# A change to a kernel

A Trainium2 kernel in raw Bass. Each change is traced through the code before it is run; then its result is given, and at the end why.

## The inputs

From the reference program:

~~~python
D_MODEL = 1024
BATCH = 1
SEQ = 256
DEPTH = 1
N_MEM = 256
SSD_EXPAND = 2
D_INNER = SSD_EXPAND * D_MODEL
SSD_HEAD_DIM = 64
SSD_HEADS = D_INNER // SSD_HEAD_DIM
SSD_GROUPS = 4
SSD_STATE = 128
CONV_WIDTH = 4
SSD_CHUNK = 128
XBC_DIM = D_INNER + 2 * SSD_GROUPS * SSD_STATE
MLA_HEADS = 16
QK_NOPE_DIM = 64
QK_ROPE_DIM = 32
QK_HEAD_DIM = QK_NOPE_DIM + QK_ROPE_DIM
V_HEAD_DIM = 64
Q_LORA_RANK = 384
KV_LORA_RANK = 256
ROPE_THETA = 10000.0
Q_BLOCK = 128
XA_HEADS = 4
XA_HEAD_DIM = D_MODEL // XA_HEADS
N_EXPERT_GROUPS = 4
EXPERTS_PER_GROUP = 8
N_EXPERTS = N_EXPERT_GROUPS * EXPERTS_PER_GROUP
TOP_K = 2
D_EXPERT = 256
RMS_EPS = 1e-6
IN_SPLITS = (D_INNER, XBC_DIM, SSD_HEADS, Q_LORA_RANK, KV_LORA_RANK, QK_ROPE_DIM, D_MODEL, D_MODEL)
IN_PROJ_DIM = D_INNER + XBC_DIM + SSD_HEADS + Q_LORA_RANK + KV_LORA_RANK + QK_ROPE_DIM + 2 * D_MODEL
PLE_DIM = 256
MIX_WIDTH = D_MODEL
HG_WIDTH = D_MODEL // 2
HG_HEADS = 4
HG_DK = HG_WIDTH // HG_HEADS
HG_CHUNK = 64
def setup_inputs(seed=0):
    out = dict(first_inputs(seed))
    for name, value in second_inputs(seed + 1).items():
        if name != "x":
            out[name + "_2"] = value
    return out
def setup_inputs(seed=0):
    import zlib
    import numpy as np
    out = dict(_drawn_inputs(seed))
    spreads = {}
    factors = {'ssd_norm': 3.183,
     'q_a_norm': 8.0,
     'kv_a_norm': 4.364,
     'norm_xattn': 5.792,
     'norm_mem': 3.575,
     'b_router_group': 22.523,
     'b_router_expert': 25.839,
     'hg_out_norm_2': 2.814,
     'norm_moe': 6.75,
     'sb_out_norm_2': 2.807}
    for name, (base, spread) in spreads.items():
        noise = np.random.default_rng([zlib.crc32(name.encode()), seed]).standard_normal(out[name].shape)
        drawn = base * np.exp(spread * noise) if base else spread * noise
        out[name] = jnp.asarray(drawn.astype(out[name].dtype))
    for name, factor in factors.items():
        out[name] = (out[name] * factor).astype(out[name].dtype)
    return out
~~~

## The kernel

This version passes the check below. Parts that the changes do not touch are left out, as marked.

~~~python
import numpy as np
import concourse.bass as bass
from concourse import mybir
F32 = mybir.dt.float32
F32R = mybir.dt.float32r
I32 = mybir.dt.int32
U8 = mybir.dt.uint8
ALU = mybir.AluOpType
ACT = mybir.ActivationFunctionType
AX = mybir.AxisListType
KB = 1024
NEG = -1.0e30
EPS = 1e-6
NRAW = 4
NSPL = 3
PIECE = 2048
CAP = 64
def flat(x):
    if x is None:
        return []
    if isinstance(x, list):
        return [t for y in x for t in flat(y)]
    return [x]
class Prog:
    ENGINES = ("pe", "act", "dve", "pool", "sp")
    def __init__(self, part):
        self.part = part
        self.q = {e: [] for e in self.ENGINES}
        self.held = {e: [] for e in self.ENGINES}
        self.end = {}
        self.count = {}
        self.table = self.TABLES[ACT.Ln if part in ("start", "end") else ACT.Silu]
        self.tables = {0: self.table}
    TABLES = {ACT.Ln: "natural_log_exp_and_others", ACT.Exp: "natural_log_exp_and_others",
              ACT.Silu: "silu_and_others", ACT.Sigmoid: "sigmoid_and_others", ACT.Sin: "silu_and_others"}
    def put(self, e, fn, after, chain=True):
        waits = flat(after) + self.held[e]
        self.held[e] = []
        if chain and e in ("act", "dve", "pool") and e in self.end:
            waits.append((e, self.end[e], self.part))
        self.end[e] = len(self.q[e])
        self.q[e].append((fn, waits, None))
        return e, len(self.q[e]) - 1, self.part
    def dma(self, out, in_, sem, after=None, eng="sp"):
        waits = flat(after) + self.held[eng]
        self.held[eng] = []
        self.count[sem] = self.count.get(sem, 0) + 16
        self.q[eng].append((lambda e: e.dma_start(out, in_), waits, sem))
        return "dma", sem, self.count[sem]
    def last(self):
        return [(e, self.end[e], self.part) for e in ("pe", "act", "dve", "pool") if e in self.end]
    def barrier(self):
        for e in ("pe", "act", "dve", "pool"):
            self.held[e] += [t for t in self.last() if t[0] != e]
    def act(self, out, in_, func, after=None, chain=True, **kw):
        table = self.TABLES.get(func, self.table)
        if table != self.table:
            self.table = self.tables[len(self.q["act"])] = table
        return self.put("act", lambda e: e.activation(out, in_, func, **kw), after, chain)
    def tt(self, out, a, b, op, after=None, chain=True):
        return self.put("dve", lambda e: e.tensor_tensor(out, a, b, op), after, chain)
    def ts(self, out, a, s1, s2, op0, op1=None, after=None):
        if op1 is None:
            return self.put("dve", lambda e: e.tensor_scalar(out, a, s1, None, op0), after)
        return self.put("dve", lambda e: e.tensor_scalar(out, a, s1, s2, op0, op1), after)
    def stt(self, out, a, s, b, op0, op1, after=None):
        return self.put("dve", lambda e: e.scalar_tensor_tensor(out=out, in0=a, scalar=s, in1=b, op0=op0, op1=op1), after)
    def red(self, out, a, op, after=None):
        return self.put("dve", lambda e: e.tensor_reduce(out, a, AX.X, op), after)
    def copy(self, out, a, after=None):
        return self.put("dve", lambda e: e.tensor_copy(out, a), after)
    def mm(self, out, lhsT, rhs, start=True, stop=True, after=None, loose=False):
        return self.put("pe", lambda e: e.matmul(out, lhsT, rhs, start=start, stop=stop, skip_group_check=loose), after)
    def tr(self, out, in_, ident, after=None):
        return self.put("pe", lambda e: e.transpose(out, in_, ident), after)
    def emit(self, nc, sems):
        need = {e: set() for e in self.ENGINES}
        plans = {}
        for e in self.ENGINES:
# ... lines 80 to 99 left out
            plans[e] = plan
        for e, n, _ in self.last():
            need[e].add(n)
        value = {}
# ... lines 104 to 108 left out
        def run(e, eng):
            for i, (fn, todo, sem) in enumerate(plans[e]):
# ... lines 111 to 120 left out
                elif i in need[e]:
                    ins.then_inc(sems[e + self.part], 1)
            for key, n, _ in self.last():
                eng.wait_ge(sems[key + self.part], value[key][n])
        return run
class Weights:
    def __init__(self, P, raw, hi, lo, seq):
        self.P, self.raw, self.hi, self.lo, self.seq = P, raw, hi, lo, seq
        self.base, self.slots = 0, len(hi)
        self.rec = []
        self.nload = self.nsplit = self.i = 0
        self.limit = len(seq) if seq is not None else 0
        self.split_tok, self.load_tok, self.free_tok = {}, {}, {}
    def _load(self, j):
        views, n = self.seq[j][:2]
        s = j % NRAW
        tok = None
        for off, a, b, v in views:
            dst = self.raw[s][:, off:off + a * b].rearrange("p (a b) -> p a b", a=a) if len(views) == 1 else None
            if dst is None:
                tot = sum(x[2] for x in views)
                dst = self.raw[s][:, 0:a * tot].rearrange("p (a b) -> p a b", a=a)[:, :, off:off + b]
            tok = self.P.dma(dst, v, f"w{s}", after=self.split_tok.get(j - NRAW))
        self.load_tok[j] = tok
    def _split(self, j):
        n, maps = self.seq[j][1:]
        s, d = j % NRAW, (j - self.base) % self.slots
        raw, hi, lo = self.raw[s], self.hi[d], self.lo[d]
        for dst, src in maps or [(lambda x: x[:, 0:n], lambda x: x[:, 0:n])]:
            t = self.P.act(dst(hi), src(raw), ACT.Copy, after=[self.load_tok[j], self.free_tok.get(j - self.slots)], chain=False)
            self.split_tok[j] = self.P.tt(dst(lo), src(raw), dst(hi).bitcast(F32), ALU.subtract,
                                          after=[t, self.load_tok[j], self.free_tok.get(j - self.slots)], chain=False)
    def preload(self):
        while self.nload < NRAW:
            self._load(self.nload)
            self.nload += 1
    def ahead(self):
        while self.nsplit < self.limit and self.nsplit < self.i + self.slots and \
                (self.nsplit < self.slots or self.nsplit - self.slots in self.free_tok):
            while self.nload < len(self.seq) and self.nload <= self.nsplit:
                self._load(self.nload)
                self.nload += 1
            self._split(self.nsplit)
            self.nsplit += 1
        while self.nload < len(self.seq) and self.nload - NRAW < self.nsplit:
            self._load(self.nload)
            self.nload += 1
# ... lines 168 to 189 left out
    def free(self, i, tok):
        self.free_tok[i] = tok
    def state(self):
        return self.nload, self.nsplit, self.i, dict(self.load_tok)
    def enter(self, P, state, limit, hi, lo):
        self.P, self.limit = P, limit
        self.nload, self.nsplit, self.i, load = state
        self.hi, self.lo, self.base, self.slots = hi, lo, self.i, len(hi)
        self.load_tok = dict(load)
        self.split_tok = {j: None for j in range(self.nsplit)}
        self.free_tok = {j: None for j in range(self.i)}
class Banks:
    def __init__(self, P, banks):
        self.P, self.banks, self.i = P, banks, 0
        self.tok = [None] * len(banks)
    def get(self, among=None):
        among = among or range(len(self.banks))
        among = list(among)
        b = among[self.i % len(among)]
        self.i += 1
        t, self.tok[b] = self.tok[b], None
        return b, self.banks[b], t
    def free(self, b, tok):
        self.tok[b] = flat(tok)
NCONST = 8
def constants():
# ... lines 216 to 233 left out
    for i in range(7):
        L = 2 << i
        same = (p[:, None] // L) == (p[None, :] // L)
        masks[:, i, :] = same & ((p[:, None] % L) < L // 2) & ((p[None, :] % L) >= L // 2)
    reset = np.tile((np.arange(1024) % 64 != 0).astype(np.float32)[None, :], (128, 1))
    slots = np.concatenate([np.tile(np.arange(256, dtype=np.float32)[None, :], (128, 1)),
                            (128 * np.arange(16)[None, :] + p[:, None]).astype(np.float32)], axis=1)
    return {"c_slots": slots, "c_mat": cst, "c_masks": masks.reshape(128, 7 * 128), "c_reset": reset}
def program(nc, I, out, parts, mem, seq, bounds, taps=None):
    P = parts["start"]
    W = Weights(P, mem["raw"], mem["hi"][:NSPL], mem["lo"][:NSPL], seq)
    W.limit = bounds[0]
    B = Banks(P, mem["ps"])
    ends = []
    def enter(name, state, limit, count, more=0):
        nonlocal P
        P = parts[name]
        P.count = dict(count)
        W.enter(P, state, limit, mem["hi"][:NSPL + more], mem["lo"][:NSPL + more])
        B.P = P
        B.tok = [None] * len(B.banks)
        busy[0] = None
    def tap(name, ap, after):
        if taps is not None:
            t = P.dma(taps[name], ap, "taps", after=after)
            for e in ("pe", "act", "dve"):
                P.held[e].append(t)
    def kp(v, kt):
        return v.rearrange("(k p) n -> p k n", p=128)
# ... lines 263 to 270 left out
    R = mem["R"]
# ... lines 272 to 316 left out
    def split(h, l, src, after):
        t = P.act(h, src, ACT.Copy, after=after)
        return P.tt(l, src, h.bitcast(F32), ALU.subtract, after=[t] + flat(after))
    busy = [None]
    def norm_steps(res, src, nt, D, gain, dst, after, ng=1):
        n, half = ng * nt, nt // 2 if nt % 4 == 0 else 0
        t = P.act(T8[:, 0:n, :], src[:, 0:n, :], ACT.Square, after=[after, busy[0]])
        for k in range(n):
            t_hg = P.act(T8b[:, k, :], src[:, k, :], ACT.Copy, after=[t_vec], scale=gain[:, k:k + 1])
        v = T8[:, 0:n, :].rearrange("p (g k) n -> p g k n", g=ng)
        if half:
            t = P.tt(v[:, :, 0:half, :], v[:, :, 0:half, :], v[:, :, half:nt, :], ALU.add, after=[t])
        yield
        b, ps, tf = B.get()
        m = half or nt
        for k in range(m):
            tm = P.mm(ps[:, 0:256 * ng], ones[:, :], v[:, :, k, :], k == 0, k == m - 1, after=[t, tf, t_ones])
        r = mem["rs"][:, 0:256 * ng]
        t = P.act(r, ps[:, 0:256 * ng], ACT.Ln, after=[tm, t_eps, busy[0]], scale=1.0 / D, bias=epsc)
        B.free(b, t)
        t = P.act(r, r, ACT.Exp, scale=-0.5)
        yield
        cuts = list(range(0, n, nt)) if ng > 1 else [0, n // 2] if n % 4 == 0 else [0]
        for k0, k1 in zip(cuts, cuts[1:] + [n]):
            g = k0 // nt
            t2 = P.tt(dst[:, k0:k1, :], T8b[:, k0:k1, :], r[:, 256 * g:256 * g + 256].unsqueeze(1).broadcast_to([128, k1 - k0, 256]),
                      ALU.mult, after=[t, t_hg])
            res.append((k0, k1, t2))
        busy[0] = t2
    def norm(*args):
        res = []
        finish(norm_steps(res, *args))
        return res
    class Ready(list):
        pass
    def norm_split_steps(ready, src, nt, D, gain, h, l, after, ng=1):
        res = []
        yield from norm_steps(res, src, nt, D, gain, T8b, after, ng)
        for k0, k1, t in res:
            busy[0] = split(h[:, k0:k1, :], l[:, k0:k1, :], T8b[:, k0:k1, :], [t])
            ready += [busy[0]] * (k1 - k0)
    def norm_split(*args):
        ready = Ready()
        finish(norm_split_steps(ready, *args))
        return ready
    def triple(ps, h, l, xh, xl, kt, first, last, after, k0=0, loose=False, hl=None):
        tiles = next((x for x in after if isinstance(x, Ready) and len(x) == kt), None)
        after = [x for x in after if x is not tiles]
        for k in range(kt):
            st, sp = first and k == 0, last and k == kt - 1
            t = tiles[k] if tiles else None
            P.mm(ps, h(k), xh(k), st, False, after=[after, t], loose=loose)
            P.mm(ps, h(k), xl(k), False, False, loose=loose)
            t = P.mm(ps, l(k), xh(k), False, sp, loose=loose)
        return t
    side = []
    def advance():
        if side:
            try:
                next(side[0])
            except StopIteration:
                side.pop(0)
    def finish(gen=None):
        if gen is not None:
            for _ in gen:
                pass
        while gen is None and side:
            advance()
    def linear(w, c0, ncol, xh, xl, kt, ready, evac, k_cols=256):
        for c in range(c0, c0 + ncol, k_cols):
            h, l, tw, i = W.next([(0, kt, k_cols, kp(w, kt)[:, :, c:c + k_cols])])
            b, ps, tf = B.get()
            nt = k_cols // 128
            for j in range(nt):
                t = triple(ps[:, 256 * j:256 * j + 256], lambda k: h[:, k, 128 * j:128 * j + 128],
                           lambda k: l[:, k, 128 * j:128 * j + 128], lambda k: xh[:, k, :], lambda k: xl[:, k, :],
                           kt, True, True, [tw, tf, ready])
            W.free(i, t)
            B.free(b, evac((c - c0) // 128, nt, ps[:, 0:256 * nt].rearrange("p (t n) -> p t n", t=nt), t))
            advance()
    def linear_tok(w, c0, ncol, xh, xl, kt, ready, evac):
        for c in range(c0, c0 + ncol, 256):
            h, l, tw, i = W.next([(0, kt, 256, kp(w, kt)[:, :, c:c + 256])])
            b, ps, tf = B.get()
            for j in range(2):
                t = triple(ps[:, 256 * j:256 * j + 256], lambda k: xh[:, k, 128 * j:128 * j + 128],
                           lambda k: xl[:, k, 128 * j:128 * j + 128], lambda k: h[:, k, :], lambda k: l[:, k, :],
                           kt, True, True, [tw, tf, ready])
            W.free(i, t)
            B.free(b, evac(c - c0, ps[:, :].rearrange("p (t n) -> p t n", t=2), t))
            advance()
    def transposes(dst, srcs, after):
        toks = []
        for g in range(0, len(srcs), 4):
            b, ps, tf = B.get()
            n = min(4, len(srcs) - g)
            for j in range(n):
                t = P.tr(ps[:, 128 * j:128 * j + 128], srcs[g + j], ident, after=[after, tf, t_id])
            t = P.copy(dst(g, n), ps[:, 0:128 * n].rearrange("p (a n) -> p a n", a=n), after=[t])
            B.free(b, t)
            toks.append(t)
        return toks[-1]
# ... lines 419 to 441 left out
    dtT, acT = R("dtT", [128, 256], F32, 20 * KB), R("acT", [128, 256], F32, 21 * KB)
    dtk = R("dtk", [128, 2, 2, 32], F32, 22 * KB)
    qa, ckv, kpe = R("qa", [128, 3, 256], F32, 10 * KB), R("ckv", [128, 2, 256], F32, 13 * KB), R("kpe", [128, 256], F32, 15 * KB)
    P.barrier()
    rep4 = [(lambda x: x[:, 0:1024].rearrange("p (k c d) -> p k c d", k=8, c=4),
             lambda x: x[:, 0:256].rearrange("p (k d) -> p k d", k=8).unsqueeze(2).broadcast_to([128, 8, 4, 32]))]
    h, l, tw, i = W.next([(0, 8, 32, kp(w_in, 8)[:, :, 5120:5152])], rep4, 1024)
    b, ps, tf = B.get()
# ... lines 450 to 452 left out
    s1, s2, s3 = T8[:, 4, :], T8[:, 5, :], T8[:, 6, :]
    t = P.ts(s1, ps[:, 0:256], dtb, None, ALU.add, after=[t, t_c])
    B.free(b, t)
    t = P.act(s2, s1, ACT.Abs, after=[t])
    t = P.act(s2, s2, ACT.Exp, after=[t], scale=-1.0)
    t = P.act(s3, s2, ACT.Ln, scale=1.0, bias=1.0)
    t_dt = P.stt(dtT[:, :], s1, 0.0, s3, ALU.max, ALU.add, after=[t])
    t = P.act(small[:, 3:4], alog, ACT.Exp, after=[t_c])
    t = P.ts(s1, dtT[:, :], small[:, 3:4], -1.0, ALU.mult, ALU.mult, after=[t])
    for c in range(2):
        t_ac = P.put("dve", lambda e, c=c: e.tensor_tensor_scan(
            acT[:, 128 * c:128 * c + 128], ones[:, 0:128], s1[:, 128 * c:128 * c + 128], 0.0, ALU.mult, ALU.add), [t_ones])
    dest = [(qa, 0), (qa, 1), (qa, 2), (ckv, 0), (ckv, 1)]
    def ev_lora(f, n, ps, t, base):
        for j in range(n):
            d, k = dest[base + j]
            t = P.copy(d[:, k, :], ps[:, j, :], after=[t])
        return t
# ... lines 471 to 483 left out
    for j, src in enumerate((dtT, acT)):
        for c in range(2):
            n = 2 * j + c
            t = P.tr(ps[:, 128 * n:128 * n + 128], src[:, 128 * c:128 * c + 128], ident, after=[tf, t_dt, t_ac])
    t_dtk = P.copy(dtk[:, :, :, :], ps[:, :].rearrange("p (a c n) -> p a c n", a=2, c=2)[:, :, :, 0:32], after=[t])
    B.free(b, t_dtk)
    tap("dtT", dtT[:, :], t_dtk)
    tap("acT", acT[:, :], t_dtk)
    for j in range(2):
        t_dsk = P.copy(dsk[64 * j:64 * j + 64, :],
# ... lines 494 to 496 left out
    t = P.copy(tmp, posi[:, :], after=[t_c, t_u])
    t = P.ts(ang, tmp, invf, None, ALU.mult)
    TWO = 2.0 * np.pi
    C1 = 6.28125
# ... lines 501 to 503 left out
    MAGIC = 12582912.0
    for i, shift in ((0, np.pi / 2), (1, 0.0)):
        P.ts(nn, ang, 1.0 / TWO, shift / TWO, ALU.mult, ALU.add)
        P.ts(nn, nn, MAGIC, MAGIC, ALU.add, ALU.subtract)
        P.stt(tmp, nn, -C1, ang, ALU.mult, ALU.add)
        P.stt(tmp, nn, -C2, tmp, ALU.mult, ALU.add)
        P.stt(tmp, nn, -C3, tmp, ALU.mult, ALU.add)
        P.ts(tmp, tmp, float(np.float32(shift)), None, ALU.add)
        P.ts(tmp, tmp, float(np.float32(3.1415925)), float(np.float32(-3.1415925)), ALU.min, ALU.max)
        t = P.copy(cs[:, i, :], tmp)
    t_cs = P.act(cs[:, :, :], cs[:, :, :], ACT.Sin, after=[t])
    tap("cs", cs[:, :, :], t_cs)
    BT, CT = R("BT", [128, 4, 256], F32, 0), R("CT", [128, 4, 256], F32, 4 * KB)
    xs = R("xs", [128, 16, 256], F32, 24 * KB)
    xdt = R("xdt", [128, 2, 2048], F32, 40 * KB)
    Btok = R("Btok", [128, 4, 128], F32, 8 * KB)
    cw, cb = col["conv_w"], col["conv_b"]
# ... lines 521 to 523 left out
    def ev_conv(ch, n, ps, t, put):
        toks = []
        for j in range(n):
            c = ch + j
            s = slot[0] % 4
            slot[0] += 1
            a = acc[:, s, :]
            t1 = P.act(a, ps[:, j, :], ACT.Identity, after=[t, t_vec, acc_tok[s]],
                       scale=cw[:, 72 + c:73 + c], bias=cb[:, c:c + 1])
            for k in range(3):
                sh = 3 - k
                t1 = P.stt(a[:, sh:256], ps[:, j, 0:256 - sh], cw[:, 24 * k + c:24 * k + c + 1], a[:, sh:256],
                           ALU.mult, ALU.add, after=[t1])
            t2 = P.act(put(c), a, ACT.Silu, after=[t1])
            acc_tok[s] = t2
            toks.append(t1)
        last_silu[0] = t2
        return toks
    last_silu = [None]
    linear(w_in, 4096, 1024, xh, xl, 8, t_u,
           lambda f, n, ps, t: ev_conv(16 + f, n, ps, t, lambda c: BT[:, c - 16, :] if c < 20 else CT[:, c - 20, :]))
    t_bc = last_silu[0]
    linear(w_in, 2048, 2048, xh, xl, 8, t_u, lambda f, n, ps, t: ev_conv(f, n, ps, t, lambda c: xs[:, c, :]))
    t_xs = last_silu[0]
    tap("BT", BT[:, :, :], t_bc)
    tap("xs", xs[:, :, :], t_xs)
    b, ps, tf = B.get()
    for g in range(4):
        t = P.tr(ps[:, 128 * g:128 * g + 128], BT[:, g, 0:128], ident, after=[t_bc, tf])
    t_btok = P.copy(Btok[:, :, :], ps[:, :].rearrange("p (a n) -> p a n", a=4), after=[t])
    B.free(b, t_btok)
    for c in range(2):
        for g in range(4):
            b, ps, tf = B.get()
            for j in range(4):
                t = P.tr(ps[:, 128 * j:128 * j + 128], xs[:, 4 * g + j, 128 * c:128 * c + 128], ident, after=[t_xs, tf])
            t_xdt = P.tt(xdt[:, c, 512 * g:512 * g + 512].rearrange("p (h d) -> p h d", d=64),
                         ps[:, :].rearrange("p (h d) -> p h d", d=64),
                         dtk[:, 0, c, 8 * g:8 * g + 8].unsqueeze(2).broadcast_to([128, 8, 64]), ALU.mult, after=[t, t_dtk])
            B.free(b, t_xdt)
    acb = R("acb", [128, 8, 256], F32, 56 * KB)
    M = R("M", [128, 2, 8, 128], F32, 64 * KB)
    CE = R("CE", [128, 8, 128], F32, 72 * KB)
    xw = R("xw", [128, 512], F32, 16 * KB)
    S0 = R("S0", [128, 512], F32, 18 * KB)
    dte = R("dte", [128, 8], F32, 23 * KB)
    CB = R("CB", [128, 2, 128], F32, 20 * KB)
    below = R("below", [128, 128], F32, 23 * KB + 512)
    P.ts(below[:, :], n_sl, 0.0, None, ALU.is_equal, after=[t_c])
    def ssd_steps():
        t_y = t_pe = None
        for g in range(4):
            for q in range(4):
                b, ps, tf = B.get()
                for j in range(2):
                    hd = 8 * g + 2 * q + j
                    t = P.mm(ps[:, 256 * j:256 * j + 256], ident[0:32, hd:hd + 1].broadcast_to([32, 128]), acT[0:32, :],
                             after=[t_ac, tf])
                t_acb = P.act(acb[:, 2 * q:2 * q + 2, :], ps[:, :].rearrange("p (a n) -> p a n", a=2), ACT.Copy,
                              after=[t, t_y])
                B.free(b, t_acb)
            b, ps, tf = B.get()
            for c in range(2):
                t = P.mm(ps[:, 128 * c:128 * c + 128], BT[:, g, 128 * c:128 * c + 128], CT[:, g, 128 * c:128 * c + 128],
                         after=[t_bc, tf])
            t_cb = P.tt(CB[:, :, :], ps[:, 0:256].rearrange("p (c n) -> p c n", c=2),
                        below[:, :].unsqueeze(1).broadcast_to([128, 2, 128]), ALU.mult, after=[t])
            B.free(b, t_cb)
            t = P.tt(dte[:, :], acb[:, :, 127], dtk[:, 1, 0, 8 * g:8 * g + 8], ALU.subtract, after=[t_acb, t_dtk])
            t_dte = P.act(dte[:, :], dte[:, :], ACT.Exp, after=[t])
            t_ce = P.act(CE[:, :, :], acb[:, :, 128:256], ACT.Exp, after=[t_pe])
            for c in range(2):
                for hl in range(8):
                    t_m = P.ts(M[:, c, hl, :], acb[:, hl, 128 * c:128 * c + 128], dtk[:, 1, c, 8 * g + hl:8 * g + hl + 1], 0.0,
                               ALU.subtract, ALU.min, after=[t_pe])
                P.act(M[:, c, :, :], M[:, c, :, :], ACT.Exp, after=[t_m])
                if c == 0:
                    t_xw = P.tt(xw[:, :].rearrange("p (h d) -> p h d", d=64),
                                xdt[:, 0, 512 * g:512 * g + 512].rearrange("p (h d) -> p h d", d=64),
                                dte[:, :].unsqueeze(2).broadcast_to([128, 8, 64]), ALU.mult, after=[t_dte, t_pe])
                    t_me0 = P.last()
            t_me = [t_me0, P.last()]
            for c in range(2):
                t_m = P.tt(M[:, c, :, :], M[:, c, :, :], CB[:, c, :].unsqueeze(1).broadcast_to([128, 8, 128]),
                           ALU.mult, after=[t_me[c]])
            t_ce = P.tt(CE[:, :, :], CE[:, :, :], CT[:, g, 128:256].unsqueeze(1).broadcast_to([128, 8, 128]), ALU.mult,
                        after=[t_ce, t_bc])
            yield
            b, ps, tf = B.get()
            t = P.mm(ps[:, :], Btok[:, g, :], xw[:, :], after=[t_xw, t_btok, tf])
            t_s0 = P.copy(S0[:, :], ps[:, :], after=[t, t_pe])
            B.free(b, t_s0)
            for q in range(4):
                b, ps, tf = B.get()
                for j in range(2):
                    hl = 2 * q + j
                    hd = 8 * g + hl
                    o = 64 * j
                    P.mm(ps[o:o + 64, 0:128], xdt[:, 0, 64 * hd:64 * hd + 64], M[:, 0, hl, :], after=[t_m, t_xdt, tf])
                    P.mm(ps[o:o + 64, 128:256], xdt[:, 1, 64 * hd:64 * hd + 64], M[:, 1, hl, :], True, False)
                    t_pe = P.mm(ps[o:o + 64, 128:256], S0[:, 64 * hl:64 * hl + 64], CE[:, hl, :], False, True,
                                after=[t_s0, t_ce])
                i = 4 * g + q
                t_y = P.stt(xs[:, i, :], xs[:, i, :], dsk[:, i:i + 1], ps[:, 0:256], ALU.mult, ALU.add, after=[t_pe, t_dsk])
                B.free(b, t_y)
            yield
        t_ys[0] = t_y
    t_sz = [None]
    def ev_z(f, n, ps, t):
        t_sz[0] = P.act((T8, T8b)[f // 8][:, f % 8:f % 8 + n, :], ps, ACT.Copy, after=[t, last_acc])
        return t_sz[0]
    t_ys = [None]
    last_acc = P.last()
    side.append(ssd_steps())
    advance()
    linear(w_in, 0, 2048, xh, xl, 8, t_u, ev_z)
    finish()
    YAh, YAl = R("YAh", [128, 16, 256], F32R, 40 * KB), R("YAl", [128, 16, 256], F32R, 56 * KB)
    t_ya = Ready()
    def ya_steps():
        t_z = []
        for g in range(2):
            sz = (T8, T8b)[g]
            t_z.append(P.act(sz[:, :, :], sz[:, :, :], ACT.Silu, after=[t_sz[0]]))
        for g in range(2):
            t = P.tt(xs[:, 8 * g:8 * g + 8, :], xs[:, 8 * g:8 * g + 8, :], (T8, T8b)[g][:, :, :], ALU.mult, after=[t_z[g], t_ys[0]])
        for g in range(0, 16, 8):
            yield from norm_split_steps(t_ya, xs[:, g:g + 8, :], 4, 512, col["ssd_norm"][:, g:g + 8],
                                        YAh[:, g:g + 8, :], YAl[:, g:g + 8, :], [t], 2)
    side.append(ya_steps())
    advance()
    G = R("G", [128, 8, 256], F32, 0)
    t_g = [None]
    def ev_gate(f, n, ps, t):
        t_g[0] = P.act(G[:, f:f + n, :], ps, ACT.Copy, after=[t, t_ys[0]])
        return t_g[0]
    linear(w_in, 5824, 1024, xh, xl, 8, t_u, ev_gate)
    def ev_ssd(f, n, ps, t):
        t_g[0] = P.tt(G[:, f:f + n, :], G[:, f:f + n, :], ps, ALU.mult, after=[t, t_g0])
        return t_g[0]
    finish()
    t_g0 = P.act(G[:, :, :], G[:, :, :], ACT.Sigmoid)
    linear(I["w_ssd_out"][0], 0, 1024, YAh, YAl, 16, t_ya, ev_ssd, k_cols=128)
    tap("G", G[:, :, :], t_g[0])
    t_gs = t_g[0]
    P.barrier()
    XCh, XCl = R("XCh", [128, 5, 256], F32R, 16 * KB), R("XCl", [128, 5, 256], F32R, 21 * KB)
    t1 = norm_split(qa, 3, 384, col["q_a_norm"], XCh[:, 0:3, :], XCl[:, 0:3, :], [t_lora])
    t_xc = norm_split(ckv, 2, 256, col["kv_a_norm"], XCh[:, 3:5, :], XCl[:, 3:5, :], [t_lora])
    qn, qp = R("qn", [128, 8, 256], F32, 26 * KB), R("qp", [128, 4, 256], F32, 34 * KB)
    kn, V = (R("kn", [128, 8, 256], F32, 38 * KB), T8b), R("V", [128, 2, 1024], F32, 46 * KB)
# ... lines 675 to 729 left out
    for hl in range(4):
# ... lines 731 to 740 left out
    SC = 96.0 ** -0.5
    t_pv = t_ptr = None
    nqk4 = n_qk.unsqueeze(1).broadcast_to([128, 4, 128])
    for g in range(4):
        b0, p0, f0 = B.get()
        bs = [B.get() for _ in range(2)]
        for hl in range(4):
# ... lines 748 to 755 left out
            t1 = P.mm(d1, qP[:, 128:256], kP[:, :], False, True)
        ta = P.stt(Pm0[:, :, :], p0[:, :].rearrange("p (a n) -> p a n", a=4), SC, nqk4, ALU.mult, ALU.add, after=[t0, t_ptr])
        B.free(b0, ta)
        for j in range(2):
            bb, pp, _ = bs[j]
            v = pp[:, :].rearrange("p (a n) -> p a n", a=2)
            P.ts(Pm1[:, 2 * j:2 * j + 2, 0:128], v[:, :, 0:128], SC, None, ALU.mult, after=[t1, t_ptr])
            ta = P.stt(Pm1[:, 2 * j:2 * j + 2, 128:256], v[:, :, 128:256], SC,
                       n_qk.unsqueeze(1).broadcast_to([128, 2, 128]), ALU.mult, ALU.add)
            B.free(bb, ta)
        P.red(sm[:, 0:4], Pm0[:, :, :], ALU.max)
        P.red(sm[:, 4:8], Pm1[:, :, :], ALU.max)
        t = P.ts(sm[:, 8:16], sm[:, 0:8], -1.0, None, ALU.mult)
        for hl in range(4):
            P.act(Pm0[:, hl, :], Pm0[:, hl, :], ACT.Exp, after=[t], bias=sm[:, 8 + hl:9 + hl], accum_out=sm[:, 16 + hl:17 + hl])
            t2 = P.act(Pm1[:, hl, :], Pm1[:, hl, :], ACT.Exp, bias=sm[:, 12 + hl:13 + hl], accum_out=sm[:, 20 + hl:21 + hl])
        P.put("dve", lambda e: e.reciprocal(sm[:, 24:32], sm[:, 16:24]), [t2])
        P.tt(Pm0[:, :, :], Pm0[:, :, :], sm[:, 24:28].unsqueeze(2).broadcast_to([128, 4, 128]), ALU.mult)
        t = P.tt(Pm1[:, :, :], Pm1[:, :, :], sm[:, 28:32].unsqueeze(2).broadcast_to([128, 4, 256]), ALU.mult)
        bt = [B.get() for _ in range(3)]
        for hl in range(4):
# ... lines 777 to 797 left out
    def ev_gate2(f, n, ps, t):
        t_g[0] = P.act(G2[:, f:f + n, :], ps, ACT.Sigmoid, after=[t])
        return t_g[0]
# ... lines 801 to 803 left out
    def ev_mla(f, n, ps, t):
        t = P.tt(G2[:, f:f + n, :], G2[:, f:f + n, :], ps, ALU.mult, after=[t, t_g0])
        P.tt(G[:, f:f + n, :], G[:, f:f + n, :], G2[:, f:f + n, :], ALU.add, after=[t_gs])
        t_g[0] = t_mx[0] = split(MXh[:, f:f + n, :], MXl[:, f:f + n, :], G[:, f:f + n, :], P.last())
        return t
    t_mx = [None]
    linear(I["w_mla_out"][0], 0, 1024, OAh, OAl, 8, t_oa, ev_mla)
    def ev_res(f, n, ps, t):
        t_g[0] = P.tt(H[:, f:f + n, :], H[:, f:f + n, :], ps, ALU.add, after=[t])
        return t_g[0]
# ... lines 814 to 817 left out
    memin, memT = R("memin", [128, 2, 1024], F32, 0), R("memT", [128, 8, 256], F32, 8 * KB)
    t_mem = P.dma(memin[:, :, :], I["mem"][0].rearrange("(t p) d -> p t d", p=128), "mem", after=P.last())
    for d0 in range(0, 8, 2):
        b, ps, tf = B.get()
# ... lines 822 to 832 left out
    def ev_to(dst):
        def ev(f, n, ps, t):
            t_g[0] = P.act(dst[:, f:f + n, :], ps, ACT.Copy, after=[t])
            return t_g[0]
        return ev
    def ev_tok(dst):
        def ev(c, ps, t):
            t_g[0] = P.act(dst[:, :, c:c + 256], ps, ACT.Copy, after=[t])
            return t_g[0]
        return ev
# ... lines 843 to 847 left out
    PXT = [R(f"PXT{j}", [128, 4, 256], F32, (24 + 4 * j) * KB) for j in range(2)]
    OXh, OXl = R("OXh", [128, 8, 256], F32R, 0), R("OXl", [128, 8, 256], F32R, 8 * KB)
    toks = []
    for j in range(2):
# ... lines 852 to 856 left out
        for r in range(2):
            t2 = P.ts(Px[j][:, 2 * r:2 * r + 2, :], bs[r][1][:, :].rearrange("p (a n) -> p a n", a=2), 1.0 / 16, None, ALU.mult, after=[t])
            B.free(bs[r][0], t2)
        sj = sm[:, 64 * j:64 * j + 64]
        P.red(sj[:, 0:4], Px[j][:, :, :], ALU.max)
        t = P.ts(sj[:, 8:12], sj[:, 0:4], -1.0, None, ALU.mult)
        for hd in range(4):
            t2 = P.act(Px[j][:, hd, :], Px[j][:, hd, :], ACT.Exp, after=[t], bias=sj[:, 8 + hd:9 + hd], accum_out=sj[:, 16 + hd:17 + hd])
        P.put("dve", lambda e, sj=sj: e.reciprocal(sj[:, 24:28], sj[:, 16:20]), [t2])
        toks.append(P.tt(Px[j][:, :, :], Px[j][:, :, :], sj[:, 24:28].unsqueeze(2).broadcast_to([128, 4, 256]), ALU.mult))
    for mj in range(2):
        for r in range(2):
# ... lines 869 to 898 left out
    t = P.tt(lg[:, :, 0:36], ps[:, 0:128].rearrange("p (a n) -> p a n", a=2)[:, :, 0:36],
             brt[:, 0:36].unsqueeze(1).broadcast_to([128, 2, 36]), ALU.add, after=[t, t_c])
    B.free(b, t)
    tap("lg", lg[:, :, 0:36], t)
    def first_of(dst, v, mx, n, s):
        P.ts(dst, v, mx, None, ALU.is_equal)
        P.ts(s, dst, -1000.0, 1000.0, ALU.mult, ALU.add)
        P.tt(s, s, iota[:, 0:n], ALU.add)
        P.red(rt[:, 255:256], s, ALU.min)
        return P.ts(dst, iota[:, 0:n], rt[:, 255:256], None, ALU.is_equal)
    slots = R("slots", [128, 272], F32, 38 * KB)
    flag = mem["flag"]
# ... lines 911 to 914 left out
    rk = R("rk", [128, 2, 64], F32, 3 * KB)
    t_slots = P.dma(slots[:, :], I["c_slots"], "slots", after=P.last())
    P.put("dve", lambda e: e.memset(comb[:, :, :], 0.0), None)
    P.tt(strict[:, :], ones[:, :], tri, ALU.subtract)
    for j in range(2):
        gl, el = lg[:, j, 0:4], lg[:, j, 4:36]
# ... lines 921 to 925 left out
        P.red(gm, gl, ALU.max)
        t = P.ts(ng, gm, -1.0, None, ALU.mult)
        t = P.act(e4, gl, ACT.Exp, after=[t], bias=ng, accum_out=gs)
        P.put("dve", lambda e, gw=gw, gs=gs: e.reciprocal(gw, gs), [t])
        first_of(og, gl, gm, 4, s4)
        P.tt(big, el.rearrange("p (g e) -> p g e", g=4), og.unsqueeze(2).broadcast_to([128, 4, 8]), ALU.mult)
        P.tt(ein, big[:, 0, :], big[:, 1, :], ALU.add)
        P.tt(ein, ein, big[:, 2, :], ALU.add)
        P.tt(ein, ein, big[:, 3, :], ALU.add)
        P.red(m1, ein, ALU.max)
        first_of(o1, ein, m1, 8, s8)
        P.ts(ea, o1, -3.0e38, None, ALU.mult)
        P.tt(ea, ein, ea, ALU.add)
        P.red(m2, ea, ALU.max)
        first_of(o2, ea, m2, 8, s8)
        t = P.tt(dl, m2, m1, ALU.subtract)
        t = P.act(w2, dl, ACT.Exp, after=[t])
        P.ts(dn, w2, 1.0, None, ALU.add, after=[t])
        P.put("dve", lambda e, w1=w1, dn=dn: e.reciprocal(w1, dn), None)
        P.tt(w1, w1, gw, ALU.mult)
        P.tt(w2, w2, w1, ALU.mult)
        for k, o in enumerate((o1, o2)):
            P.tt(ohs[:, j, k, :].rearrange("p (g e) -> p g e", g=4), o.unsqueeze(1).broadcast_to([128, 4, 8]),
                 og.unsqueeze(2).broadcast_to([128, 4, 8]), ALU.mult)
        P.ts(comb[:, j, 0:32], ohs[:, j, 0, :], w1, None, ALU.mult)
        P.stt(comb[:, j, 0:32], ohs[:, j, 1, :], w2, comb[:, j, 0:32], ALU.mult, ALU.add)
        t = P.tt(sel[:, j, :], ohs[:, j, 0, :], ohs[:, j, 1, :], ALU.add)
    b, ps, tf = B.get()
# ... lines 954 to 960 left out
    for j in range(2):
        t = P.stt(rk[:, j, 0:32], iota, 64.0, ps[:, 64 * j:64 * j + 32], ALU.mult, ALU.add)
        for k in range(2):
            P.tt(rk[:, j, 32:64], ohs[:, j, k, :], rk[:, j, 0:32], ALU.mult)
# ... lines 965 to 977 left out
    def gated(pfx, steps, xh, xl, ready, group):
# ... lines 979 to 986 left out
        def up(e):
            g, u, _, scale, ts = steps[e]
            res = []
            for w in (g, u):
# ... lines 991 to 1003 left out
            B.free(bu, t)
            if scale is not None:
                t = P.tt(hs[s][:, :, :], hs[s][:, :, :], scale.unsqueeze(1).broadcast_to([128, 2, 256]), ALU.mult, after=[ts])
            return split(ah[s][:, :, :], al[s][:, :, :], hs[s][:, :, :], [t, used[s]])
        def down(e, ta):
# ... lines 1009 to 1022 left out
        for e0 in range(0, n, group):
            for e in range(e0 + group, min(e0 + 2 * group, n)):
                ta[e] = up(e)
            for e in range(e0, min(e0 + group, n)):
                t = down(e, ta[e])
        return [y[:, :].rearrange("p (a n) -> p a n", a=2) for y in ybanks], t
    wg, wu, wd = I["w_exp_gate"][0], I["w_exp_up"][0], I["w_exp_down"][0]
    def add_y(ys, t):
        for j in range(4):
            P.tt(H[:, 2 * j:2 * j + 2, :], H[:, 2 * j:2 * j + 2, :], ys[j], ALU.add, after=[t])
    def dense():
        for q in range(16):
            b, ps, tf = B.get()
            for j in range(2):
                e = 2 * q + j
                t2 = P.mm(ps[:, 256 * j:256 * j + 256], ident[0:32, e:e + 1].broadcast_to([32, 128]), combT[0:32, :], after=[t, tf])
            t_cb = P.act(CBt[:, 2 * q:2 * q + 2, :], ps[:, :].rearrange("p (a n) -> p a n", a=2), ACT.Copy, after=[t2])
            B.free(b, t_cb)
        add_y(*gated("moe", [(wg[e], wu[e], wd[e], CBt[:, e, :], t_cb) for e in range(32)], XUh, XUl, None, 2))
    def sparse():
        XTh, XTl = R("XTh", [128, 2, 1024], F32R, 0), R("XTl", [128, 2, 1024], F32R, 8 * KB)
        Pg = [R(f"Pg{i}", [128, 2, 256], F32R, (16 + 2 * i) * KB) for i in range(2)]
        PT = [R(f"PT_{i}", [128, 256], F32R, (20 + i) * KB) for i in range(2)]
# ... lines 1046 to 1058 left out
        for i in range(4):
            o = 64 * (1 - i % 2)
            for x in (ah[i], al[i]):
                t_z = P.ts(x[:, :, o:o + 64], ones[:, 0:128].rearrange("p (a n) -> p a n", a=2), 0.0, None, ALU.mult,
                           after=[t_slots])
        for g in range(8):
            t_pg = P.ts(pg[:, g, :, :], comb[:, :, 32:34], -256.0 * g, None, ALU.add)
        for j in range(2):
            for q in range(2):
# ... lines 1068 to 1076 left out
        def gather(g):
            s = g % 2
            for j in range(2):
                P.ts(eq[j][:, :], iota256, pg[:, g, j, 0:1], None, ALU.is_equal)
                t = P.stt(Pg[s][:, j, :], iota256, pg[:, g, j, 1:2], eq[j][:, :], ALU.is_equal, ALU.add, after=used)
            yield
            b, ps, tf = B.get(range(4))
            for r in range(2):
# ... lines 1085 to 1093 left out
            for q in range(4):
                for x, X, eng in ((XTh, Xgh, "act"), (XTl, Xgl, "dve")):
# ... lines 1096 to 1107 left out
                    toks.append(t3)
                    yield
            ready[g] = toks
        def up(e):
# ... lines 1112 to 1121 left out
            t = P.act(x[r, :], ps[r, 0:256], ACT.Silu, after=[t, turned[p % 2]])
            t = P.stt(x[r, :], x[r, :], wsl[r, p:p + 1], ps[r, 256:512], ALU.mult, ALU.mult, after=[t, ready[g]])
            B.free(b, t)
            return t
        turned = [None, None]
        def turn(p, t):
# ... lines 1128 to 1135 left out
            for u, c in own:
                t3 = P.tt(al[u][:, :, c], v[:, :, c], ah[u][:, :, c].bitcast(F32), ALU.subtract, after=[t3, used[u]])
            B.free(b, t3)
            return t3
# ... lines 1140 to 1155 left out
        def leave(p, t):
            s = p % 2
            P.ts(eq[0][:, :], posrow[:, 0, :], sid[:, p:p + 1], None, ALU.is_equal)
            P.stt(PT[s][:, :], posrow[:, 1, :], sid[:, p:p + 1], eq[0][:, :], ALU.is_equal, ALU.add, after=[back[s]])
            for f in range(2):
                c = slice(512 * f, 512 * f + 512)
                td = split(Yh[s][:, c], Yl[s][:, c], dbanks[f][1][:, :], [t, back[s]])
                B.free(dbanks[f][0], td)
            return td
        def scatter(p, t):
            s = p % 2
            for d in range(8):
                ps = ybanks[d // 2][:, 256 * (d % 2):256 * (d % 2) + 256]
                c = slice(128 * d, 128 * d + 128)
                P.mm(ps, Yh[s][:, c], PT[s][:, :], p == 0 and d % 2 == 0, False, after=[t], loose=True)
                t2 = P.mm(ps, Yl[s][:, c], PT[s][:, :], False, p == 15, loose=True)
            back[s] = t2
            return t2
        def step():
            if not work:
                return
            try:
                next(work[0])
            except StopIteration:
                work.pop()
# ... lines 1181 to 1221 left out
    reset = R("reset", [128, 1024], F32, 70 * KB)
    t_reset = P.dma(reset[:, :], I["c_reset"], "reset", after=P.last())
    t_u2 = norm_split(H, 8, 1024, col["attn_pre_norm_2"], XUh[:, :, :], XUl[:, :, :], [t_h])
    w2 = I["w_in_2"][0]
# ... lines 1226 to 1229 left out
    def ev_f(dst, func):
        def ev(f, n, ps, t):
            t_g[0] = P.act(dst[:, f:f + n, :], ps, func, after=[t])
            return t_g[0]
        return ev
# ... lines 1235 to 1246 left out
    P.tt(lb[:, 0:4], gam[:, 0:4], gam[:, 4:8], ALU.max, after=[t_vec])
    P.tt(lb[:, 4:8], gam[:, 0:4], lb[:, 0:4], ALU.subtract)
    t = P.tt(lb[:, 8:12], gam[:, 4:8], lb[:, 0:4], ALU.subtract)
    t = P.act(lb[:, 12:20], lb[:, 4:12], ACT.Exp, after=[t])
    t = P.tt(lb[:, 20:24], lb[:, 12:16], lb[:, 16:20], ALU.add, after=[t])
    t = P.act(lb[:, 20:24], lb[:, 20:24], ACT.Ln, after=[t])
    P.tt(lb[:, 24:28], lb[:, 4:8], lb[:, 20:24], ALU.subtract, after=[t])
    t = P.tt(lb[:, 28:32], lb[:, 8:12], lb[:, 20:24], ALU.subtract)
    lA = lb[:, 24:28].unsqueeze(2).broadcast_to([128, 4, 256])
    lC = lb[:, 28:32].unsqueeze(2).broadcast_to([128, 4, 256])
    e1, e2, e3 = (R(f"he{j}", [128, 4, 256], F32, (28 + 4 * j) * KB) for j in range(3))
# ... lines 1258 to 1262 left out
    P.stt(a(e2), a(hz), 0.0, a(e1), ALU.min, ALU.subtract, after=[t])
# ... lines 1264 to 1271 left out
    P.tt(a(e3), a(e3), a(e2), ALU.add, after=[t])
# ... lines 1273 to 1287 left out
    for lv in range(8):
        L = 2 << lv
        m = L // 2
        X = Xs[lv % 2]
# ... lines 1292 to 1352 left out
    Z = R("Z", [128, 4, 384], F32, 36 * KB)
# ... lines 1354 to 1357 left out
        for hl in range(4):
# ... lines 1359 to 1371 left out
        for hl in range(4):
# ... lines 1373 to 1380 left out
        for hl in range(4):
# ... lines 1382 to 1392 left out
    def post(src, gain, after):
        for k0, k1, t in norm(src, 8, 1024, gain, T8b, after):
            busy[0] = t = P.tt(H[:, k0:k1, :], H[:, k0:k1, :], T8b[:, k0:k1, :], ALU.add)
        return t
# ... lines 1397 to 1423 left out
    def ev_ple(f, n, ps, t):
        t = P.tt(pg[:, f:f + n, :], pg[:, f:f + n, :], ps, ALU.mult, after=[t, t_pg])
        t_g[0] = P.tt(H[:, f:f + n, :], H[:, f:f + n, :], pg[:, f:f + n, :], ALU.add, after=[t_h])
        return t
# ... lines 1428 to 1439 left out
def build(nc, I, out, taps=None):
# ... lines 1441 to 1443 left out
    def sb(name, shape, dt, offset=None):
        n = 1
        for s in shape[1:]:
            n *= s
        n *= 1 if dt == U8 else 4
        if offset is None:
            offset = at[0]
            at[0] += (n + 63) // 64 * 64
        return nc.alloc_sbuf_tensor_at(name, shape, dt, offset=offset)
# ... lines 1453 to 1477 left out
    def R(name, shape, dt, offset):
        if name not in made:
            n = 4
            for s in shape[1:]:
                n *= s
            assert offset + n <= size, (name, offset + n, size)
            made[name] = sb(name, shape, dt, rbase + offset)
        return made[name]
    mem["R"] = R
    mem["posi"] = R("posi", [128, 256], I32, 18 * KB)
    mem["ps"] = [nc.alloc_psum_tensor(f"ps{i}", [128, 512], F32) for i in range(8)]
# ... lines 1489 to 1493 left out
    sems = {n: nc.alloc_semaphore(f"s_{n}") for n in [e + n for n in names for e in Prog.ENGINES[:4]] + sorted(total)}
    runs = {n: p.emit(nc, sems) for n, p in parts.items()}
    flag = mem["flag"]
    def run(name, e):
        runs["start"](name, e)
        most = e.value_load(flag[0:1, 0:1])
        with e.If(most > CAP):
            runs["dense"](name, e)
        with e.If(most <= CAP):
            runs["sparse"](name, e)
        runs["end"](name, e)
    with nc.Block() as block:
        @block.tensor
        def _(e):
            run("pe", e)
        @block.scalar
        def _(e):
            run("act", e)
        @block.vector
        def _(e):
            run("dve", e)
        @block.gpsimd
        def _(e):
            run("pool", e)
        @block.sync
        def _(e):
            run("sp", e)
            for n in ("out", "taps"):
                if n in total:
                    e.wait_ge(sems[n], total[n])
def kernel(**inputs):
    import concourse.bacc as bacc
    from concourse.bass_utils import run_bass_kernel_spmd
    nc = bacc.Bacc("TRN2", target_bir_lowering=False, num_devices=1)
    arrays = {f"in_{k}": np.ascontiguousarray(v) for k, v in inputs.items()}
    arrays.update({f"in_{k}": v for k, v in constants().items()})
    aps = {k[3:]: nc.dram_tensor(k, a.shape, mybir.dt.from_np(a.dtype), kind="ExternalInput").ap() for k, a in arrays.items()}
    out = nc.dram_tensor("out_0", (1, 256, 1024), F32, kind="ExternalOutput").ap()
    build(nc, aps, out)
    r = run_bass_kernel_spmd(nc, [arrays], core_ids=[0])
    return r.results[0]["out_0"]
~~~

## The check

Each version is built for the chip and then run in the instruction-level simulator with its race detector on. The run must end, and the outputs must be finite and agree with the reference within bounds. A version can fail by a data race, a semaphore race, a deadlock, NaN or inf, wrong values, a read of memory that it has not written, or a refusal by the build. The simulator fills memory that was never written with NaN and refuses most reads of bytes that still belong to an earlier tile.

## Change 1, to the kernel above

~~~diff
--- before.py
+++ after.py
@@ -569,6 +569,8 @@
     dte = R("dte", [128, 8], F32, 23 * KB)
     CB = R("CB", [128, 2, 128], F32, 20 * KB)
     below = R("below", [128, 128], F32, 23 * KB + 512)
+    nac = R("nac", [128, 2, 32], F32, 23 * KB + 64)
+    P.ts(nac[:, :, :], dtk[:, 1, :, :], -1.0, None, ALU.mult, after=[t_dtk])
     P.ts(below[:, :], n_sl, 0.0, None, ALU.is_equal, after=[t_c])
     def ssd_steps():
         t_y = t_pe = None
@@ -592,22 +594,23 @@
             t = P.tt(dte[:, :], acb[:, :, 127], dtk[:, 1, 0, 8 * g:8 * g + 8], ALU.subtract, after=[t_acb, t_dtk])
             t_dte = P.act(dte[:, :], dte[:, :], ACT.Exp, after=[t])
             t_ce = P.act(CE[:, :, :], acb[:, :, 128:256], ACT.Exp, after=[t_pe])
+            t_xw = P.tt(xw[:, :].rearrange("p (h d) -> p h d", d=64),
+                        xdt[:, 0, 512 * g:512 * g + 512].rearrange("p (h d) -> p h d", d=64),
+                        dte[:, :].unsqueeze(2).broadcast_to([128, 8, 64]), ALU.mult, after=[t_dte, t_pe])
+            t_e = [None, None]
+            for hl in range(8):
+                t_e[0] = P.ts(M[:, 0, hl, :], acb[:, hl, 0:128], dtk[:, 1, 0, 8 * g + hl:8 * g + hl + 1], 0.0,
+                              ALU.subtract, ALU.min, after=[t_acb, t_pe])
+                t_e[1] = P.act(M[:, 1, hl, :], acb[:, hl, 128:256], ACT.Abs, after=[t_pe],
+                               bias=nac[:, 1, 8 * g + hl:8 * g + hl + 1])
             for c in range(2):
-                for hl in range(8):
-                    t_m = P.ts(M[:, c, hl, :], acb[:, hl, 128 * c:128 * c + 128], dtk[:, 1, c, 8 * g + hl:8 * g + hl + 1], 0.0,
-                               ALU.subtract, ALU.min, after=[t_pe])
-                P.act(M[:, c, :, :], M[:, c, :, :], ACT.Exp, after=[t_m])
-                if c == 0:
-                    t_xw = P.tt(xw[:, :].rearrange("p (h d) -> p h d", d=64),
-                                xdt[:, 0, 512 * g:512 * g + 512].rearrange("p (h d) -> p h d", d=64),
-                                dte[:, :].unsqueeze(2).broadcast_to([128, 8, 64]), ALU.mult, after=[t_dte, t_pe])
-                    t_me0 = P.last()
-            t_me = [t_me0, P.last()]
+                t_e[c] = P.act(M[:, c, :, :], M[:, c, :, :], ACT.Exp, after=[t_e[c]], scale=1.0 - 2.0 * c)
             for c in range(2):
                 t_m = P.tt(M[:, c, :, :], M[:, c, :, :], CB[:, c, :].unsqueeze(1).broadcast_to([128, 8, 128]),
-                           ALU.mult, after=[t_me[c]])
+                           ALU.mult, after=[t_e[c]])
             t_ce = P.tt(CE[:, :, :], CE[:, :, :], CT[:, g, 128:256].unsqueeze(1).broadcast_to([128, 8, 128]), ALU.mult,
                         after=[t_ce, t_bc])
+            yield
             yield
             b, ps, tf = B.get()
             t = P.mm(ps[:, :], Btok[:, g, :], xw[:, :], after=[t_xw, t_btok, tf])
@@ -626,7 +629,6 @@
                 i = 4 * g + q
                 t_y = P.stt(xs[:, i, :], xs[:, i, :], dsk[:, i:i + 1], ps[:, 0:256], ALU.mult, ALU.add, after=[t_pe, t_dsk])
                 B.free(b, t_y)
-            yield
         t_ys[0] = t_y
     t_sz = [None]
     def ev_z(f, n, ps, t):
~~~

### Trace

1. The diff, hunk by hunk.
 - Setup: a new region tile `nac` [128,2,32] F32 at 23 KB + 64, filled by one vector `P.ts` from `dtk[:, 1, :, :]` times -1.
 - Group body: the `t_xw` product moves ahead of the decay work. `M[:, 0]` stays on the vector engine (subtract, min 0). `M[:, 1]` becomes a scalar-engine `Abs` with bias `nac[:, 1, h]`. The two `Exp` calls get `scale=1.0 - 2.0 * c`. `t_me` (two `P.last()` snapshots) becomes `t_e[c]`.
 - Yields: a second `yield` follows the first, and the one at the end of the group goes away.

2. Does `nac` overlap a live tile? It takes 2*32*4 = 256 bytes, so bytes 23616 to 23872 of the region (23 KB = 23552). `dte` takes 8*4 = 32 bytes, 23552 to 23584. `below` starts at 24064 and takes 512, ending at 24576, where `xs` begins. `dtk` is 2*2*32*4 = 512 bytes from 22528, ending at 23040. `CB` covers 20 to 21 KB and `acT` 21 to 22 KB. Among the printed tiles live here the bytes are free. The lines that define `dsk` and `acc` are left out, so they cannot be placed. The later `XCl` (21 to 26 KB) covers these bytes, but `P.barrier()` stands just before it and makes its writers wait for the scalar engine's last read.

3. Is `nac` written before it is read? The writer is `P.ts(nac[:, :, :], dtk[:, 1, :, :], -1.0, None, ALU.mult, after=[t_dtk])`, and `t_dtk` is the copy that fills all of `dtk`. The reader is `P.act(M[:, 1, hl, :], ..., ACT.Abs, after=[t_pe], bias=nac...)`, with `t_pe = None` in group 0. That call names no vector token. Just before it on the same queue stands `t_dte = P.act(dte, dte, ACT.Exp, after=[t])`, where `t` is the vector subtract into `dte`. `put` appends `(e, self.end[e], self.part)` for every chained vector or scalar instruction, so that subtract starts only after every earlier vector instruction, `nac` included, has completed. The Abs instructions wait in turn on their scalar predecessors. The path nac, below, dte subtract, Exp on dte, Exp on CE, Abs is thus made of completion waits, which the Trainium skill asks for even between instructions of one engine. The missing token costs nothing.

4. Other reads of the Abs. `acb[:, hl, 128:256]` was written by scalar copies, and the same chain covers it. The vector `P.ts` on `M[:, 0]` reads `acb` and names `t_acb`. The next group overwrites `acb` with `after=[t, t_y]`; `t_y` is a vector instruction after all vector reads of `acb`, and scalar reads are chained. No overwrite runs ahead of a read.

5. Writes into `M`. In group 1 the Abs writes `M[:, 1]`, last touched by the vector CB product and read by matmuls of group 0. `t_pe` is the last such matmul (g=0, q=3, j=1). Matmuls complete in program order by the TensorE page of the Trainium skill, and those matmuls waited on `t_m`, the second CB product. Both earlier users are therefore done. `M[:, 0]` gets the same `t_pe` on the vector side. The two engines write disjoint halves: 8*128*4 = 4096 bytes each.

6. Does dropping the `P.last()` waits lose an order? They made the CB products wait for the last scalar, vector and tensor instructions. The product for c=0 needs the c=0 Exp: `t_e[0]` is rebound to that Exp, which itself waited on the eighth vector subtract. The product for c=1 needs the c=1 Exp, now `t_e[1]`, chained behind eight Abs. `CB` was written on the vector engine. The tensor-engine part of the old wait guarded nothing more than `t_pe` does.

7. Values. `s1 = dt * exp(alog) * -1` is at most zero and the scan adds it up per chunk of 128, so `ac` falls along a chunk. For c=0 nothing changes: scale 1 on min(ac[l] - ac[s], 0). For c=1 the Abs gives |ac[l] - ac[s]|, and scale -1 gives exp(-|d|). Where l >= s, d <= 0, so this equals exp(d). Where l < s it lies in (0, 1] and `below` zeroes it through CB. Head 0 of group 0 uses `nac[:, 1, 0]`, head 4 of group 2 index 20, the last index 31; all match `dtk[:, 1, 1, h]`. Signs and chunk agree.

8. Legality. Bias is a [128,1] fp32 SBUF column on 128 partitions, an ordinary pointer operand. `Abs` is not in `TABLES`, so `act` keeps the current table, set by the preceding Exp. By the ScalarE page abs sits in every set, and the dt section already runs Abs under the Ln/Exp set. No wrong table follows.

9. `t_xw` moved: it waits on `t_dte` and `t_pe`, the latter past the previous group's matmul reading `xw`. `dte` is next written by a later vector instruction. The order holds.

10. Yields by hand. The first `advance()` stops at the first yield of g=0. The z `linear` has 2048/256 = 8 trips: trip 1 reaches the empty second yield; trip 2 runs the tensor part of g=0 plus the first part of g=1; trip 4 does g=1 and g=2; trip 6 g=2 and g=3; trip 8 the tensor part of g=3, sets `t_ys[0]` and ends. `finish()` then finds nothing. `ya_steps` reads a set `t_ys[0]`.

11. Can the new interleaving deadlock or mix banks? Every `B.get` is paired with a `B.free` inside one segment, so no bank is held over a yield. Every wait names an instruction already recorded, so recording order satisfies all queues, and no cycle forms. `emit` is partly left out and unchanged; semaphore values derive from the plans.

12. Forecast. Nothing found fails. The riskiest new access is the bias read of `nac` with no token of its own, closed by `t_dte = P.act(..., after=[t])` and the chain in `put`. What remains is an unprinted tile in the gap at 23 KB + 64. The version should pass.

Verdict before the run: it passes the check (chance of passing: 90 in 100).

### Result

The version passed the check.

## Why change 1 passed

A near version produced NaN or inf:

~~~text
NonfiniteError: dt.float32@acb_92_set+256:[[2048, 128], [1, 128]]_acted has 61 nonfinite elements, 0.372314453125%
~~~

From that version to this one:

~~~diff
--- before.py
+++ after.py
@@ -598,10 +598,15 @@
                         xdt[:, 0, 512 * g:512 * g + 512].rearrange("p (h d) -> p h d", d=64),
                         dte[:, :].unsqueeze(2).broadcast_to([128, 8, 64]), ALU.mult, after=[t_dte, t_pe])
+            t_e = [None, None]
+            for hl in range(8):
+                t_e[0] = P.ts(M[:, 0, hl, :], acb[:, hl, 0:128], dtk[:, 1, 0, 8 * g + hl:8 * g + hl + 1], 0.0,
+                              ALU.subtract, ALU.min, after=[t_acb, t_pe])
+                t_e[1] = P.act(M[:, 1, hl, :], acb[:, hl, 128:256], ACT.Abs, after=[t_pe],
+                               bias=nac[:, 1, 8 * g + hl:8 * g + hl + 1])
             for c in range(2):
-                for hl in range(8):
-                    t_m = P.act(M[:, c, hl, :], acb[:, hl, 128 * c:128 * c + 128], ACT.Exp, after=[t_pe],
-                                bias=nac[:, c, 8 * g + hl:8 * g + hl + 1])
-                t_m = P.stt(M[:, c, :, :], M[:, c, :, :], 1.0, CB[:, c, :].unsqueeze(1).broadcast_to([128, 8, 128]),
-                            ALU.min, ALU.mult, after=[t_m])
+                t_e[c] = P.act(M[:, c, :, :], M[:, c, :, :], ACT.Exp, after=[t_e[c]], scale=1.0 - 2.0 * c)
+            for c in range(2):
+                t_m = P.tt(M[:, c, :, :], M[:, c, :, :], CB[:, c, :].unsqueeze(1).broadcast_to([128, 8, 128]),
+                           ALU.mult, after=[t_e[c]])
             t_ce = P.tt(CE[:, :, :], CE[:, :, :], CT[:, g, 128:256].unsqueeze(1).broadcast_to([128, 8, 128]), ALU.mult,
                         after=[t_ce, t_bc])
~~~

The deciding point is the decay factor above the diagonal. `acT` is a scan of non-positive steps, so for l < s the difference ac[l] - ac[s] is positive and can be large. This version never exponentiates it: chunk 0 keeps `ALU.subtract, ALU.min` with 0.0 before Exp, and chunk 1 takes `ACT.Abs` and then Exp with `scale=1.0 - 2.0 * c`, which is -1. Both exponents are at most 0, so Exp stays between 0 and 1, and the zeros that `below` put into `CB` remove the unwanted half.

The near version ran Exp straight on `acb[:, hl, 128 * c:128 * c + 128]` with bias `nac` and clamped afterwards with `ALU.min` against 1.0. The message names an `acb` view at +256, rows of 128, "_acted", with 61 nonfinite elements of 16384 (0.3723 %): the Exp result overflowed before the min could act. The rule comes from the message: a nonfinite activation result is itself an error, whatever a later instruction does to it.

The new bias read carries no `nac` token. The chain in `put` orders it: the vector write of `nac`, the later `dte` subtract, then `t_dte` with `after=[t]`, then the scalar chain.

On a chip. No chip run of this version is shown, and a pass in the simulator leaves that open.

The trace in hindsight. Step 7 decided it: "min(ac[l] - ac[s], 0)" for chunk 0, where the reported view lies (+256 in rows of 2048 is head 1, chunk 0), and "exp(-|d|)" for chunk 1 are the bounds the near version lacked, though the step treats them as a matter of values and does not name overflow. Step 3 closes the token-less `nac` read by the completion chain. No step's conclusion is false; step 5 is loose in that `t_pe` itself reads `S0` and `CE` and stands just after the last matmul that reads `M[:, 1]`. Step 2 left open whether an unprinted tile such as `dsk` or `acc` shares `nac`'s bytes; the pass shows no harm from it in the simulator. Steps 2 and 11 lean on left-out lines and say so.

To carry over. When a clamp is moved across an Exp, or replaced by another form, check that the exponent is bounded before the Exp on every element, masked ones included, since a later min or mask does not undo a nonfinite intermediate in this check.
